# Finer splitting of the weight-slab hi/lo cuts in the sparse-attention loop, with an earlier first left operand in the feed-forward

A Trainium2 kernel in raw Bass, reviewed for correctness before it was run.

## The reference

~~~python
import jax, jax.numpy as jnp
from jax import lax
import numpy as np
D_MODEL = 1024
BATCH = 1
SEQ = 512
DEPTH = 1
HEAD_DIM = 64
SB_HEADS = 8
SA_HEADS = 8
SA_KV_HEADS = 2
IDX_HEADS = 8
IDX_DIM = 32
TOPK_MAX = 256
Q_BLOCK = 128
D_FF = 4 * D_MODEL
EPS = 1e-6
SB_W = SB_HEADS * HEAD_DIM
SA_QW = SA_HEADS * HEAD_DIM
SA_KVW = SA_KV_HEADS * HEAD_DIM
IDX_QW = IDX_HEADS * IDX_DIM
SPLIT_SIZES = (SB_W, SB_W, SB_W, SA_QW, SA_KVW, SA_KVW, IDX_QW, IDX_DIM, IDX_HEADS, D_MODEL, D_MODEL)
PROJ_W = SB_W * 3 + SA_QW + 2 * SA_KVW + IDX_QW + IDX_DIM + IDX_HEADS + 2 * D_MODEL
kernel_name = "hybrid_stickbreak_dsa_gated_block"
def _rmsnorm(x, g):
    xf = x.astype(jnp.float32)
    xf = xf * lax.rsqrt(jnp.mean(xf * xf, axis=-1, keepdims=True) + EPS)
    return (xf * g.astype(jnp.float32)).astype(x.dtype)
def _split_cols(p):
    offs = np.cumsum(SPLIT_SIZES)[:-1].tolist()
    return jnp.split(p, offs, axis=-1)
def _stick_breaking(q, k, v):
    B, S, H, D = q.shape
    nblk = S // Q_BLOCK
    scale = D ** -0.5
    key_pos = jnp.arange(S)
    def block(i):
        qb = lax.dynamic_slice_in_dim(q, i * Q_BLOCK, Q_BLOCK, axis=1)
        z = jnp.einsum('bthd,bshd->bhts', qb, k,
                       preferred_element_type=jnp.float32) * scale
        qpos = i * Q_BLOCK + jnp.arange(Q_BLOCK)
        causal = key_pos[None, :] < qpos[:, None]
        log_beta = jax.nn.log_sigmoid(z)
        log_1mb = jnp.where(causal, jax.nn.log_sigmoid(-z), 0.0)
        later = lax.cumsum(log_1mb, axis=3, reverse=True) - log_1mb
        attn = jnp.where(causal, jnp.exp(log_beta + later), 0.0)
        return jnp.einsum('bhts,bshd->bthd', attn.astype(v.dtype), v)
    out = lax.map(block, jnp.arange(nblk))
    return out.transpose(1, 0, 2, 3, 4).reshape(B, S, H * D)
def _gather_rows(a, idx):
    return jax.vmap(lambda ab, ib: ab[ib])(a, idx)
def _dsa_attention(q, k, v, q_idx, k_idx, w_idx, slopes, top_k):
    B, S, Hq, D = q.shape
    Hkv = k.shape[2]
    G = Hq // Hkv
    Hi, Di = q_idx.shape[2], q_idx.shape[3]
    nblk = S // Q_BLOCK
    key_pos = jnp.arange(S)
    slopes_g = slopes.reshape(Hkv, G)
    def block(i):
        start = i * Q_BLOCK
        qpos = start + jnp.arange(Q_BLOCK)
        qb = lax.dynamic_slice_in_dim(q, start, Q_BLOCK, axis=1)
        qib = lax.dynamic_slice_in_dim(q_idx, start, Q_BLOCK, axis=1)
        wb = lax.dynamic_slice_in_dim(w_idx, start, Q_BLOCK, axis=1)
        rel = jnp.einsum('bthd,bsd->bths', qib, k_idx,
                         preferred_element_type=jnp.float32) * (Di ** -0.5)
        score = jnp.einsum('bth,bths->bts', wb.astype(jnp.float32), jax.nn.relu(rel))
        score = jnp.where(key_pos[None, None, :] <= qpos[None, :, None], score, -jnp.inf)
        _, idx = lax.top_k(score, top_k)
        valid = idx <= qpos[None, :, None]
        k_sel = _gather_rows(k, idx)
        v_sel = _gather_rows(v, idx)
        qg = qb.reshape(B, Q_BLOCK, Hkv, G, D)
        s = jnp.einsum('btgrd,btkgd->btgrk', qg, k_sel,
                       preferred_element_type=jnp.float32) * (D ** -0.5)
        dist = (qpos[None, :, None] - idx).astype(jnp.float32)
        s = s - slopes_g[None, None, :, :, None] * dist[:, :, None, None, :]
        s = jnp.where(valid[:, :, None, None, :], s, -jnp.inf)
        p = jax.nn.softmax(s, axis=-1)
        o = jnp.einsum('btgrk,btkgd->btgrd', p.astype(v.dtype), v_sel)
        return o.reshape(B, Q_BLOCK, Hq * D)
    out = lax.map(block, jnp.arange(nblk))
    return out.transpose(1, 0, 2, 3).reshape(B, S, Hq * D)
def setup_inputs(seed: int = 0) -> dict:
    key = jax.random.key(seed)
    ks = jax.random.split(key, 16)
    L = DEPTH
    def nrm(k, shape, fan_in):
        return jax.random.normal(k, shape, jnp.float32) * (fan_in ** -0.5)
    def gain(k, shape):
        return 1.0 + 0.02 * jax.random.normal(k, shape, jnp.float32)
    return {
        "x": jax.random.normal(ks[0], (BATCH, SEQ, D_MODEL), jnp.float32),
        "norm_mix": gain(ks[1], (L, D_MODEL)),
        "w_in": nrm(ks[2], (L, D_MODEL, PROJ_W), D_MODEL),
        "q_norm_sb": gain(ks[3], (L, HEAD_DIM)),
        "k_norm_sb": gain(ks[4], (L, HEAD_DIM)),
        "q_norm_sa": gain(ks[5], (L, HEAD_DIM)),
        "k_norm_sa": gain(ks[6], (L, HEAD_DIM)),
        "w_branch_sb": nrm(ks[7], (L, SB_W, D_MODEL), SB_W),
        "w_branch_sa": nrm(ks[8], (L, SA_QW, D_MODEL), SA_QW),
        "w_out": nrm(ks[9], (L, D_MODEL, D_MODEL), D_MODEL),
        "norm_mlp": gain(ks[10], (L, D_MODEL)),
        "w_ff1": nrm(ks[11], (L, D_MODEL, D_FF), D_MODEL),
        "w_ff2": nrm(ks[12], (L, D_FF, D_MODEL), D_FF),
    }
def reference(x, norm_mix, w_in, q_norm_sb, k_norm_sb, q_norm_sa, k_norm_sa,
              w_branch_sb, w_branch_sa, w_out, norm_mlp, w_ff1, w_ff2):
    B, S, _ = x.shape
    top_k = min(TOPK_MAX, S // 4)
    slopes = jnp.exp2(-8.0 * jnp.arange(1, SA_HEADS + 1, dtype=jnp.float32) / SA_HEADS)
    for l in range(DEPTH):
        h = _rmsnorm(x, norm_mix[l])
        proj = h @ w_in[l]
        (q_sb, k_sb, v_sb, q_sa, k_sa, v_sa,
         q_ix, k_ix, w_ix, g_sb, g_sa) = _split_cols(proj)
        q_sb = _rmsnorm(q_sb.reshape(B, S, SB_HEADS, HEAD_DIM), q_norm_sb[l])
        k_sb = _rmsnorm(k_sb.reshape(B, S, SB_HEADS, HEAD_DIM), k_norm_sb[l])
        v_sb = v_sb.reshape(B, S, SB_HEADS, HEAD_DIM)
        o_sb = _stick_breaking(q_sb, k_sb, v_sb)
        q_sa = _rmsnorm(q_sa.reshape(B, S, SA_HEADS, HEAD_DIM), q_norm_sa[l])
        k_sa = _rmsnorm(k_sa.reshape(B, S, SA_KV_HEADS, HEAD_DIM), k_norm_sa[l])
        v_sa = v_sa.reshape(B, S, SA_KV_HEADS, HEAD_DIM)
        q_ix = q_ix.reshape(B, S, IDX_HEADS, IDX_DIM)
        w_ix = w_ix * (IDX_HEADS ** -0.5)
        o_sa = _dsa_attention(q_sa, k_sa, v_sa, q_ix, k_ix, w_ix, slopes, top_k)
        merged = (jax.nn.sigmoid(g_sb) * (o_sb @ w_branch_sb[l])
                  + jax.nn.sigmoid(g_sa) * (o_sa @ w_branch_sa[l]))
        x = x + merged @ w_out[l]
        h2 = _rmsnorm(x, norm_mlp[l])
        x = x + jnp.square(jax.nn.relu(h2 @ w_ff1[l])) @ w_ff2[l]
    return x
_drawn_inputs = setup_inputs
def setup_inputs(seed=0):
    import zlib
    import numpy as np
    out = dict(_drawn_inputs(seed))
    spreads = {}
    factors = {'q_norm_sb': 8.0, 'k_norm_sb': 8.0, 'q_norm_sa': 8.0, 'k_norm_sa': 8.0, 'norm_mlp': 3.367}
    for name, (base, spread) in spreads.items():
        noise = np.random.default_rng([zlib.crc32(name.encode()), seed]).standard_normal(out[name].shape)
        drawn = base * np.exp(spread * noise) if base else spread * noise
        out[name] = __import__('jax').numpy.asarray(drawn.astype(out[name].dtype))
    for name, factor in factors.items():
        out[name] = (out[name] * factor).astype(out[name].dtype)
    return out
~~~

## The kernel before

This version passed the check below.

Parts that the change does not touch are left out, as marked.

~~~python
from contextlib import ExitStack
import concourse.bass as bass
from concourse import mybir
ALU = mybir.AluOpType
ACT = mybir.ActivationFunctionType
AX = mybir.AxisListType
F32 = mybir.dt.float32
F32R = mybir.dt.float32r
I32 = mybir.dt.int32
BF16 = mybir.dt.bfloat16
P = 128
S = 512
D = 1024
FF = 4 * D
TB = S // P
KD = D // P
HD = 64
SBH = 8
SAH, SAKV = 8, 2
GQ = SAH // SAKV
IXH, IXD = 8, 32
TOPK = min(256, S // 4)
EPS = 1e-6
MASKED = -1e30
TAKEN = -3e38
C_QSB, C_KSB, C_VSB, C_QSA, C_KVI = 0, 512, 1024, 1536, 2048
C_KW = 2560
C_GATE = 2600
RAW, CUT, SLAB = 4, 2, 2048
GROUPS = [C_KVI, C_QSB, C_KSB, C_QSA, C_VSB]
KVI, QSB, KSB, QSA, VSB = range(5)
SL_PROJ = 0
SL_GATE = SL_PROJ + 2 * len(GROUPS)
SL_BR = SL_GATE + 8
SL_OUT = SL_BR + 4
SL_FF = SL_OUT + 4
FG = 8
A11, S2, A12, S1, S4, S3, A22 = range(7)
HI = [A11, A12, S1, S2, S3, S4, A22]
PE_TURN = {FG - 2: [A11, S2, A12, S1, S3, S4, A22], FG - 1: [A11, S2, S1, A12, S3, S4, A22]}
LEFT_TURN = {FG - 1: [A11, A12, S2, S1, S3, S4, A22]}
RIGHT_TURN = {FG - 1: PE_TURN[FG - 1]}
def place(turns, g, q):
    return turns[g].index(q) if isinstance(g, int) and g in turns else q
OUT_PARTS = [(A12, 0, 0), (A12, 1, 0), (S3, 0, 0), (S3, 1, 0), (S4, 0, 0), (S4, 1, 0), (A22, 0, 0),
             (A22, 1, 0), (A22, 1, 1)]
PART = {A12: (0, 0), S1: (2, 1), S4: (0, 1), S3: (2, 1), A22: (2, 0)}
ZCOL = [0, 512, 1024, 896]
ZW = 1280
WARM = (1, 2)
def block_kernel(nc, x, norm_mix, w_in, q_norm_sb, k_norm_sb, q_norm_sa, k_norm_sa,
                 w_branch_sb, w_branch_sa, w_out, norm_mlp, w_ff1, w_ff2, out):
    ctx = ExitStack()
    with ctx:
        def sb(name, shape, dt, where=ctx):
            return where.enter_context(nc.sbuf_tensor(name, shape, dt))
        def sem(name):
            return ctx.enter_context(nc.semaphore(name))
# ... lines 59 to 124 left out
        SQ = 8
# ... lines 126 to 147 left out
        def home_at(g, q):
            return late_home[g, q] if isinstance(g, int) and (g, q) in late_home else home[q]
        tok = [slot(0), slot(1)]
        kw_sb = slot(6)
# ... lines 152 to 164 left out
        MOFF = [0, 128, 384, 768]
# ... lines 166 to 169 left out
        qs_hi = {b: home_lo[:, (b - 2) * S:(b - 1) * S].rearrange("p (r t) -> p r t", r=GQ) for b in (2, 3)}
        qs_lo = {b: t[:, S:2 * S].rearrange("p (r t) -> p r t", r=GQ) for b, t in ((2, sp_hi), (3, sp_lo))}
        sa_bias = [qo_sb[:, 2 * j + 1, :] for j in range(4)]
        pT = [kv_sb[:, j].rearrange("p a b -> p (a b)").rearrange("p (g i r t) -> p g i r t", g=SAKV, i=4, r=2)
              for j in range(2)]
        ps = ctx.enter_context(nc.psum_tensor("ps", [P, 8 * S], F32))
        def bank(j, a=0, b=S):
            return ps[:, j * S + a:j * S + b]
        x_in = [sem(f"x_in{j}") for j in range(TB)]
        x2_in = [sem(f"x2_in{j}") for j in range(TB)]
        mix_row_in = sem("mix_row_in")
        one_row_made = sem("one_row_made")
        mix_spread = sem("mix_spread")
        mlp_gain_in = sem("mlp_gain_in")
        gains_in = sem("gains_in")
        half_in = [sem(f"half_in{j}") for j in range(2)]
        half_hi = sem("half_hi")
        half_cut = sem("half_cut")
        kw_in = sem("kw_in")
        raw_in = [sem(f"raw_in{j}") for j in range(RAW)]
        hi_done = sem("hi_done")
        lo_done = sem("lo_done")
        half_done = sem("half_done")
        pool_self = sem("pool_self")
        dve_self = sem("dve_self")
        act_self = sem("act_self")
        ident_done = sem("ident_done")
        const_made = sem("const_made")
        const_cut = sem("const_cut")
        dist_done = sem("dist_done")
        mask0 = sem("mask0")
        gain_t = sem("gain_t")
        gain_ready = sem("gain_ready")
        kw_hi_done = sem("kw_hi_done")
        kw_cut = sem("kw_cut")
        row_sq = sem("row_sq")
        half_sq = sem("half_sq")
        row_ready = sem("row_ready")
        row_scaled = sem("row_scaled")
        nt_done = sem("nt_done")
        nt_hi = sem("nt_hi")
        nt_cut = sem("nt_cut")
        proj_done = sem("proj_done")
# ... lines 213 to 267 left out
        f1_relu = sem("f1_relu")
        f1_sq = sem("f1_sq")
        s_made = sem("s_made")
        l_hi = sem("l_hi")
# ... lines 272 to 284 left out
        def slab_source(i):
            if i < SL_GATE:
                g, half = divmod(i - SL_PROJ, 2)
                return [(0, P, 4, rows(win, half * 512, 4, GROUPS[g], 512))]
            if i < SL_BR:
                return [(0, P, 8, rows(win, 0, 8, C_GATE + 256 * (i - SL_GATE), 256))]
            if i < SL_OUT:
                q = i - SL_BR
# ... lines 293 to 302 left out
        def slab_used(i):
            if i < SL_GATE:
                g, half = divmod(i - SL_PROJ, 2)
                return (proj_done, 4 * g + 4) if half or g == 0 else (half_done, g)
            if i < SL_BR:
                return gate_done, 2 * (i - SL_GATE) + 2
            if i < SL_OUT:
                return br_done, 4 * (i - SL_BR) + 4
            n, half = divmod(i - SL_OUT, 2)
            return (wo_done, 4 * n + 4) if half or n == 1 else (half_done, len(GROUPS))
        def ff_arrived(j, g):
            return raw_in[(SL_FF + j) % RAW], 16 * g + slab_arrived(SL_FF - RAW + j)[1] + 16
        def ff_slab(n, half):
            if isinstance(n, int) and n == 0 and half == 0:
                return cut3_hi[:, :], cut3_lo[:, :]
            return cut_hi[:, half, :], cut_lo[:, half, :]
        def prod_end(g, q):
            return 14 * g + 2 * place(PE_TURN, g, q) + 2
        def cut_slot(i, part, k, nk):
            w = SLAB // nk
            return part[:, i % CUT, k * w:(k + 1) * w]
        def act_cut(i, part=0, parts=1):
            if part == 0:
                nc.scalar.wait_ge(*slab_arrived(i))
                if i >= CUT:
                    nc.scalar.wait_ge(*slab_used(i - CUT))
            w = SLAB // parts
            cut = nc.scalar.activation(cut_slot(i, cut_hi, part, parts), raw[:, i % RAW, part * w:(part + 1) * w], ACT.Copy)
            if part == parts - 1:
                cut.then_inc(hi_done, 1)
        def dve_cut(i, part=0, parts=1):
            nc.vector.wait_ge(hi_done, i + 1)
            w = SLAB // parts
            cut = nc.vector.tensor_tensor(cut_slot(i, cut_lo, part, parts), raw[:, i % RAW, part * w:(part + 1) * w],
                                          cut_slot(i, cut_hi, part, parts).bitcast(F32), ALU.subtract)
            if part == parts - 1:
                cut.then_inc(lo_done, 1)
        def stationary_weights(i, k, nk, col, dst, rhs_hi, rhs_lo, start, stop):
            w_hi = cut_slot(i, cut_hi, k, nk)[:, col:col + P]
            w_lo = cut_slot(i, cut_lo, k, nk)[:, col:col + P]
            nc.tensor.matmul(dst, w_hi, rhs_hi, start=start, stop=False)
            nc.tensor.matmul(dst, w_hi, rhs_lo, start=False, stop=False)
            return nc.tensor.matmul(dst, w_lo, rhs_hi, start=False, stop=stop)
        def moving_weights(i, k, dst, l_hi, l_lo, start, stop):
            w_hi, w_lo = cut_slot(i, cut_hi, k, 4), cut_slot(i, cut_lo, k, 4)
            nc.tensor.matmul(dst, l_hi, w_hi, start=start, stop=False)
            nc.tensor.matmul(dst, l_hi, w_lo, start=False, stop=False)
            return nc.tensor.matmul(dst, l_lo, w_hi, start=False, stop=stop)
        def proj_bank(g, m):
            return (0, 1, 6, 7)[m] if g == VSB else m
        def gate_bank(f):
            return 6 if f == 0 or f >= 8 and f % 2 else 7
        def score_bank(n):
            b, r = divmod(n // 2, GQ)
# ... lines 357 to 363 left out
        def _(sp):
# ... lines 365 to 382 left out
            for m in range(2, TB):
                sp.dma_start(x_tok[:, m, :], x_d[m * P:(m + 1) * P, :]).then_inc(x_in[m], 16)
            for j, g in enumerate((q_norm_sb, k_norm_sb, q_norm_sa, k_norm_sa)):
                sp.dma_start(gain_rows[j:j + 1, :].rearrange("o (a b) -> o a b", b=HD),
                             g.unsqueeze(1).to_broadcast([1, 2, HD])).then_inc(gains_in, 16)
# ... lines 388 to 450 left out
        def _(pool):
# ... lines 452 to 480 left out
            for g in range(4):
                nh = 2 if g == KVI else 8
                for m in range(TB):
                    if g == KSB and m != 2:
                        b = (1, 2, None, 3)[m]
                        pool.wait_ge(score_done, 8 * b)
                        diag = topmask[b][:, b * P:(b + 1) * P]
# ... lines 488 to 503 left out
            for n in range(32):
                b, w = n // 8, (n // 8 + 1) * P
                bias = sa_bias[n % 4][:, 0:w]
                if n == 4:
                    for i in range(SL_GATE + 2, SL_GATE + 5):
                        pool.wait_ge(hi_done, i + 1)
                        pool.wait_ge(lo_done, i)
                        pool.tensor_tensor(cut_lo[:, i % CUT, :], raw[:, i % RAW, :], cut_hi[:, i % CUT, :].bitcast(F32),
# ... lines 512 to 514 left out
                if n % 8 == 0:
                    if b:
                        pool.wait_ge(mask_ready, b)
                    link(pool.tensor_scalar(bias, dist[:, (3 - b) * P:S], -0.5, None, ALU.mult))
                    pool.tensor_tensor(bias, bias, topmask[b], ALU.add).then_inc(bias_done, 1)
                else:
                    pool.wait_ge(bias_done, n)
                    pool.tensor_scalar(bias, sa_bias[(n - 1) % 4][:, 0:w], 2.0 ** (sa_head(n - 1) - sa_head(n)), None,
                                       ALU.mult).then_inc(bias_done, 1)
            for f in range(8):
                pool.wait_ge(br_out, 8 * (f // 4) + 4 + f % 4 + 1)
                pool.tensor_tensor(gates[:, f, :], gates[:, f, :], gates[:, 8 + f, :], ALU.add).then_inc(mg_sum, 1)
            for m in range(TB):
                rows_rsqrt(TB + m)
            def left_low(g, q):
                pool.wait_ge(l_hi, 7 * g + HI.index(q) + 1)
                return pool.tensor_tensor(left_lo[:, q], left[q], left_hi[:, q].bitcast(F32), ALU.subtract).then_inc(l_lo, 1)
            def left_parts(g, first=False):
                if not first:
                    pool.wait_ge(l_lo, 7 * g)
                    pool.wait_ge(s_made, 4 * g)
                pool.wait_ge(f1_sq, 4 * g + 4)
                pool.tensor_tensor(sum_of[S1], h21, h22, ALU.add).then_inc(s_made, 1)
                left_low(g, A11)
                pool.wait_ge(s_made, 4 * g + 1)
                pool.tensor_tensor(sum_of[S2], sum_of[S1], h11, ALU.subtract).then_inc(s_made, 1)
                left_low(g, S2)
                pool.tensor_tensor(sum_of[S3], h11, h21, ALU.subtract).then_inc(s_made, 1)
                pool.wait_ge(s_made, 4 * g + 2)
                pool.tensor_tensor(sum_of[S4], h12, sum_of[S2], ALU.subtract).then_inc(s_made, 1)
                for q in (A12, S1, S4, S3, A22):
                    left_low(g, q)
            left_parts(0, first=True)
            with pool.Fori(1, FG - 1) as g:
                left_parts(g)
            def left_parts_last(g):
                pool.wait_ge(l_lo, 7 * g)
                pool.wait_ge(s_made, 4 * g)
                pool.wait_ge(f1_sq, 4 * g + 3)
                left_low(g, A11)
                pool.tensor_tensor(sum_of[S3], h11, h21, ALU.subtract).then_inc(s_made, 1)
                pool.wait_ge(f1_sq, 4 * g + 4)
                pool.tensor_tensor(sum_of[S1], h21, h22, ALU.add).then_inc(s_made, 1)
                pool.wait_ge(s_made, 4 * g + 2)
                pool.tensor_tensor(sum_of[S2], sum_of[S1], h11, ALU.subtract).then_inc(s_made, 1)
                left_low(g, A12)
                left_low(g, S2)
                left_low(g, S1)
                pool.wait_ge(s_made, 4 * g + 3)
                pool.tensor_tensor(sum_of[S4], h12, sum_of[S2], ALU.subtract).then_inc(s_made, 1)
                for q in (S3, S4, A22):
                    left_low(g, q)
            left_parts_last(FG - 1)
            for v, q in enumerate((S4, A22)):
                m, n = PART[q]
                for t in range(2):
# ... lines 571 to 574 left out
        def _(act):
            A = nc.scalar.activation
# ... lines 577 to 592 left out
            for m in range(TB):
# ... lines 594 to 596 left out
                if m == 0:
# ... lines 598 to 600 left out
                    norm_hi(0, a_hi)
                elif m == 1:
                    norm_square(1, x_tok[:, 1, :], slot(SQ, 2))
                    norm_hi(1, a_hi)
# ... lines 605 to 641 left out
            def index_start():
# ... lines 643 to 646 left out
                A(q_stack[:, 0:4, :], q_in[:, 0:4, :], ACT.Copy).then_inc(ix_ready, 1)
            def index_relus(part, cut=None):
                for u in range(4 * part, 4 * part + 4):
                    w = (u // 8 + 2) * P
# ... lines 651 to 653 left out
                    A(rel[u % 2][:, 0:w], bank(6 + u % 2, 0, w), ACT.Relu, scale=IXD ** -0.5).then_inc(relu_done, 1)
                    if cut is not None:
                        act_cut(cut, u % 4, 4)
            for g in range(5):
                if g == KVI:
# ... lines 659 to 667 left out
                if g == KVI:
                    act_half(2)
                    act_cut(2, 1, 2)
                elif g != KSB:
                    act_cut(2 * g + 2)
                if g < 4:
                    for m in range(3 if g == KVI else 0, TB):
                        if g == KSB:
                            index_relus(2 + m, 2 * g + 2 if m == 1 else None)
                        square(4 * g + m)
                if g == KVI:
# ... lines 679 to 708 left out
            for c in range(SBH // 2):
                if c:
                    act_cut(SL_GATE + 1 + c)
                decay(2 * c)
                log_of_decay(2 * c)
# ... lines 714 to 717 left out
                if c == 0:
                    act_cut(SL_GATE + 1)
                    gate_out(0)
                if c:
# ... lines 722 to 726 left out
            for n in range(32 + 2):
# ... lines 728 to 751 left out
                if n % 8 in (2, 4) and n < 32:
                    act_cut(SL_GATE + 5 + n // 8, n % 8 // 2 - 1, 2)
                if n % 4 == 1 and n < 32:
                    gate_sigmoid(n // 4)
# ... lines 756 to 788 left out
                    f_high_part(0).then_inc(f_half_hi, 1)
                act.wait_ge(wo_out, 4 + m + 1)
                act.wait_ge(row_sq, TB + m)
                norm_square(TB + m, xres[:, m, :], slot(14, 2))
                if m >= 1:
                    norm_hi(8 + 2 * (m - 1), b_hi)
                    norm_hi(9 + 2 * (m - 1), b_hi)
            f_high_part(1).then_inc(f_hi, 1)
            norm_hi(14, b_hi)
            norm_hi(15, b_hi)
            def ff1_bank(c, first):
                return bank(2) if first and c == 2 else bank(6 + c % 2)
            def relu(n, c, first=False):
                act.wait_ge(f1_done, 4 * n + c + 1)
                if not first:
                    act.wait_ge(s_made, 4 * (n - 1) + (3 if c % 2 == 0 else 4))
                    act.wait_ge(l_lo, 7 * (n - 1) + (1 if c % 2 == 0 else 7))
                A(hid[:, c, :], ff1_bank(c, first), ACT.Relu).then_inc(f1_relu, 1)
            def left_high(n, q, first=False):
                last = isinstance(n, int) and n == FG - 1
                if q in (A11, A12, A22):
                    act.wait_ge(f1_sq, 4 * n + (3 if last and q == A11 else 4))
                else:
                    act.wait_ge(s_made, 4 * n + (last_made if last else q_made)[q])
                if not first:
                    act.wait_ge(prod_done, prod_end(n - 1, q))
                A(left_hi[:, q], left[q], ACT.Copy).then_inc(l_hi, 1)
            q_made = {S1: 1, S2: 2, S3: 3, S4: 4}
            last_made = {S3: 1, S1: 2, S2: 3, S4: 4}
            t_turn = {S1: 1, S3: 2, S2: 3, A22: 4}
            home_of = {A11: (-1, S1), S2: (-1, A22), A12: (-1, S3), S1: (0, A11), S4: (0, S2), S3: (0, A12), A22: (0, S4)}
            def right_high(g, q, first=False):
                if q in (A11, A12, S4):
                    act.wait_ge(*ff_arrived(2 if q == A11 else 3, g))
                else:
                    act.wait_ge(t_made, 4 * g + t_turn[q])
                if first and q in (A11, A12):
                    act.wait_ge(f1_done, 2)
                elif isinstance(g, int) and (g, q) in ((FG - 2, A22), (FG - 1, A11)):
                    act.wait_ge(f1_done, 4 * (FG - 1) + 2)
                elif isinstance(g, int) and (g, q) in ((FG - 1, S1), (FG - 1, A12)):
                    act.wait_ge(f1_done, 4 * (FG - 1) + 4)
                elif isinstance(g, int) and g == FG - 1:
                    act.wait_ge(prod_done, prod_end(FG - 2, {S2: S1, S3: S3, S4: S4, A22: A22}[q]))
                elif not (first and q == S2):
                    back, user = home_of[q]
                    act.wait_ge(prod_done, prod_end(g + back, user))
                A(home_at(g, q)[0], right[q], ACT.Copy).then_inc(r_hi, 1)
            relu(0, 0, first=True)
            relu(0, 1, first=True)
            f_high(1, 0)
            relu(0, 2, first=True)
            right_high(0, A11, first=True)
            relu(0, 3, first=True)
            left_high(0, A11, first=True)
            def act_round(g, first=False):
                right_high(g, S2, first)
                for q in (A12, S1, S2):
                    left_high(g, q, first)
                right_high(g, A12, first)
                act.wait_ge(f1_done, 4 * g + 4)
                f_high(g + 1, 1)
                relu(g + 1, 0)
                for q in (S3, S4, A22):
                    left_high(g, q, first)
                right_high(g, S1)
                right_high(g, S4)
                relu(g + 1, 1)
            def act_round_end(g):
                act.wait_ge(f1_done, 4 * (g + 1) + 2)
                f_high(g + 2, 0)
                right_high(g, S3)
                relu(g + 1, 2)
                right_high(g, A22)
                right_high(g + 1, A11)
                relu(g + 1, 3)
                left_high(g + 1, A11)
            def act_last_end(g):
                right_high(g, S3)
                right_high(g, A22)
                right_high(g + 1, A11)
                relu(g + 1, 2)
                left_high(g + 1, A11)
                right_high(g + 1, S2)
                relu(g + 1, 3)
                right_high(g + 1, S1)
                left_high(g + 1, A12)
                right_high(g + 1, A12)
                left_high(g + 1, S1)
                right_high(g + 1, S3)
                left_high(g + 1, S2)
                left_high(g + 1, S3)
                right_high(g + 1, S4)
                left_high(g + 1, S4)
                left_high(g + 1, A22)
                right_high(g + 1, A22)
            act_round(0, first=True)
# ... lines 886 to 890 left out
            act_last_end(FG - 2)
        @block.vector
        def _(dve):
            count = [0]
# ... lines 895 to 898 left out
            V = nc.vector
# ... lines 900 to 916 left out
            def norm_lo(u, hi, lo):
                m, hf = divmod(u % 8, 2)
                at = (slice(None), slice(4 * hf, 4 * hf + 4), slice(m * P, (m + 1) * P))
                dve.wait_ge(nt_hi, u + 1)
                V.tensor_tensor(lo[at], bank(4 + u % 2).rearrange("p (a b) -> p a b", a=4), hi[at].bitcast(F32),
# ... lines 922 to 934 left out
            norm_scale(1, x_tok[:, 1, :], x_tok[:, 1, :], mix_gain)
            dve_cut(0, 1, 2)
            dve_half(1)
            dve_cut(1, 1, 2)
            for m in range(2, TB):
                norm_lo(2 * m - 2, a_hi, a_lo)
# ... lines 941 to 956 left out
            steps = topk_steps()
            def topk(n):
                for _ in range(n):
                    next(steps, None)
            def head_sums(n):
                g, m = divmod(n, TB)
# ... lines 963 to 968 left out
            def head_scaled(n):
# ... lines 970 to 983 left out
                else:
                    V.tensor_tensor(tok[n % 2][:, 0:nh * HD].rearrange("p (h d) -> p h d", d=HD),
                                    bank(m, 0, nh * HD).rearrange("p (h d) -> p h d", d=HD),
                                    r.unsqueeze(2).to_broadcast([P, nh, HD]), ALU.mult).then_inc(proj_out, 1)
            def index_scores(part, cut=None):
                for u in range(4 * part, 4 * part + 4):
                    b, h = u // 8 + 1, u % 8
                    dve.wait_ge(relu_done, u + 1)
                    src, wgt = rel[u % 2][:, 0:(b + 1) * P], w_tok[:, b, h:h + 1]
                    if h == 0:
                        V.tensor_scalar(topmask[b], src, wgt, None, ALU.mult).then_inc(score_done, 1)
                    else:
                        dve.wait_ge(score_done, u)
                        V.scalar_tensor_tensor(out=topmask[b], in0=src, scalar=wgt, in1=topmask[b],
                                               op0=ALU.mult, op1=ALU.add).then_inc(score_done, 1)
                    if cut is not None:
                        dve_cut(cut, u % 4, 4)
            for g in range(5):
                if g == KVI:
# ... lines 1003 to 1007 left out
                if g == QSB:
                    for m in range(TB):
# ... lines 1010 to 1013 left out
                        if m == 1:
                            dve_cut(2 * KVI + 3)
                if g == KSB:
                    dve.wait_ge(w_ready, 1)
                    index_scores(0, 2 * QSB + 3)
                    index_scores(1)
                if g == KVI:
                    dve_half(2)
                    dve_cut(2, 1, 2)
                elif g != KSB:
                    dve_cut(2 * g + 2)
                if g < 4:
                    if g == KVI:
# ... lines 1027 to 1031 left out
                    if g == KSB:
                        for m in range(TB):
                            index_scores(2 + m, 2 * g + 2 if m == 2 else None)
                            if m < 3:
                                head_sums(4 * g + m)
                            if m in (1, 2):
                                head_scaled(4 * g + m - 1)
                    for m in range(2 if g in (KVI, KSB) else 0, TB):
                        if g in (QSB, QSA) or m == 3:
                            head_sums(4 * g + m)
                        if g == QSB and m == 3:
# ... lines 1043 to 1045 left out
                        if g >= KSB:
                            topk(2 if g == QSA else 1)
                        head_scaled(4 * g + m)
                else:
                    for m in range(TB):
                        dve.wait_ge(proj_done, 16 + m + 1)
                        V.tensor_copy(v_sb[:, m, :], bank(proj_bank(VSB, m))).then_inc(proj_out, 1)
                        topk((1, 1, 4, 0)[m])
                if g in (KSB, QSA):
                    dve_cut(2 * g + 3)
                if g in (KSB, QSA):
                    topk(4)
            def zset(h):
                return ps[:, 3 * (h % 2) * S:3 * (h % 2) * S + ZW]
# ... lines 1060 to 1083 left out
                    dve.wait_ge(pt_done, n - 3)
                V.tensor_tensor_reduce(out=sa_s[j][:, 0:w], in0=score_bank(n), in1=sa_bias[j][:, 0:w],
                                       scale=-1.0, scalar=3.0e38, op0=ALU.add, op1=ALU.min,
                                       accum_out=snmax[:, j:j + 1]).then_inc(smax_done, 1)
            def pair_out(c):
                dve.wait_ge(av_done, c + 1)
                V.tensor_copy(oT_sb[:, c, :], bank(6)).then_inc(osb_out, 1)
            for c in range(SBH // 2):
                softplus(2 * c)
                softplus_cut(2 * c)
                softplus(2 * c + 1)
                topk(1 if c == 0 else 0)
                softplus_cut(2 * c + 1)
                if c == 0:
                    dve_cut(SL_GATE + 1)
                if c:
                    pair_out(c - 1)
                if c == 3:
                    sa_logits(0)
                    sa_logits(1)
                topk((7, 7, 6, 0)[c])
            for n in range(2, 32 + 2):
                if n == 4:
                    pair_out(3)
                q = n - 2
                w, j = (q // 8 + 1) * P, q % 4
                dve.wait_ge(p_done, q + 1)
                link(V.reciprocal(rcp_l[:, j:j + 1], sum_p[:, j:j + 1]))
                V.tensor_scalar(sa_s[j][:, 0:w], sa_s[j][:, 0:w], rcp_l[:, j:j + 1], None, ALU.mult).then_inc(pn_done, 1)
                if n < 32:
                    sa_logits(n)
                topk(1 if n in (8, 11, 12, 16, 17) else 0 if n < 20 else 60)
                if n in (5, 7) or n % 8 in (5, 6) and 8 < n < 32:
                    if n == 5:
                        dve.wait_ge(lo_done, SL_GATE + 5)
                    dve_cut(SL_GATE + 5 + n // 8, int(n % 8 > 5), 2)
                if n == 4:
                    dve.wait_ge(split_hi, 1)
                    V.tensor_tensor(ks_lo, k_sa[:, :], ks_hi.bitcast(F32), ALU.subtract).then_inc(split_lo, 1)
                if n in (7, 9):
                    b = (n - 3) // 2
                    dve.wait_ge(split_hi, b)
                    V.tensor_tensor(qs_lo[b], qT_sa[:, :, b * P:(b + 1) * P], qs_hi[b].bitcast(F32),
                                    ALU.subtract).then_inc(split_lo, 1)
                if n >= 8 and n % 4 == 0:
                    sa_values_out(n // 4 - 2)
            sa_values_out(7)
            for c in range(8):
                dve.wait_ge(o_hi, c + 1)
                V.tensor_tensor(b_lo[:, c, :], (oT_sb if c < 4 else qT_sa)[:, c % 4, :],
                                b_hi[:, c, :].bitcast(F32), ALU.subtract).then_inc(o_cut, 1)
            dve_cut(SL_BR + 1)
            for q in range(4):
                dve_cut(SL_BR + 2 + q)
                dve.wait_ge(*((gsb_ready, 8) if q % 2 == 0 else (gsa_ready, 4 * (q // 2) + 4)))
                for j in range(4):
                    f = 8 * (q % 2) + 4 * (q // 2) + j
# ... lines 1141 to 1148 left out
            def add_to_x(n, m):
                part = xres[:, m, n * 512:(n + 1) * 512]
                return V.tensor_tensor(part, bank(m), part, ALU.add)
            dve_cut(SL_OUT + 2)
            for m in range(TB):
                dve.wait_ge(x2_in[m], 16)
                dve.wait_ge(wo_done, m + 1)
                add_to_x(0, m).then_inc(wo_out, 1)
            dve_cut(SL_OUT + 3)
            def f_low(n, half):
                dve.wait_ge(f_hi, 2 * n + half + 1)
# ... lines 1160 to 1193 left out
            def square(n, c, first=False):
                dve.wait_ge(f1_relu, 4 * n + c + 1)
                V.scalar_tensor_tensor(out=hid[:, c, :], in0=ff1_bank(c, first), scalar=0.0, in1=hid[:, c, :],
                                       op0=ALU.max, op1=ALU.mult).then_inc(f1_sq, 1)
            def right_low(g, q):
                dve.wait_ge(r_hi, 7 * g + place(RIGHT_TURN, g, q) + 1)
                hi, lo = home_at(g, q)
                V.tensor_tensor(lo, right[q], hi.bitcast(F32), ALU.subtract).then_inc(r_lo, 1)
            def t1_made(g, first=False):
                if not first:
                    dve.wait_ge(r_lo, 7 * (g - 1) + 6)
                    dve.wait_ge(t_made, 4 * (g - 1) + 4)
# ... lines 1206 to 1213 left out
            def t2_made(g, first=False):
                if not first:
                    dve.wait_ge(r_lo, 7 * (g - 1) + 7)
                dve.wait_ge(t_made, 4 * g + 1)
# ... lines 1218 to 1222 left out
            BANK = {A11: 0, A12: 0, S2: 2, S3: 2, A22: 2, S1: 4, S4: 4}
            WROTE = {A11: (-1, S2), S2: (0, A11), A12: (-1, A12), S1: (-1, S3), S4: (-1, S4), S3: (0, S1), A22: (-1, A22)}
            def drain(g, q, first=False, last=False):
                back, wrote = WROTE[q]
                for t in range(2):
                    dve.wait_ge(prod_done, prod_end(g, q) - 1 + t)
                    if last and q == S1:
                        dve.wait_ge(z_added, t + 1)
                    elif last and q in (S4, A22):
                        dve.wait_ge(z_pool, (0 if q == S4 else 2) + t + 1)
                    elif not (first and back):
                        dve.wait_ge(drained, prod_end(g + back, wrote) - 1 + t)
                    src = bank(BANK[q] + t)
# ... lines 1236 to 1240 left out
                    else:
                        m, n = PART[q]
                        part = xres[:, m + t, n * 512:(n + 1) * 512]
                        if last and q == S3 and t == 1:
                            half = xres[:, 3, 256:512]
                            V.tensor_tensor(half, src[:, 256:512], half, ALU.add)
                        if last and q == A22 and t == 1:
                            V.tensor_tensor(part[:, 0:256], src[:, 0:256], part[:, 0:256], ALU.add).then_inc(drained, 1)
                            dve.wait_ge(prod_done, prod_end(g, q) + 1)
# ... lines 1250 to 1321 left out
            def dve_last(g):
# ... lines 1323 to 1326 left out
                add_z(S1)
                drain(g, S1, last=True)
                drain(g, A12)
                drain(g, S3, last=True)
                drain(g, S4, last=True)
                drain(g, A22, last=True)
            dve.wait_ge(wo_out, 8)
            dve_round(0, first=True)
# ... lines 1335 to 1341 left out
        def _(pe):
            T = nc.tensor
# ... lines 1344 to 1365 left out
            def first_tile():
                def part(half, k, x_part, w_part, stop=False):
                    return T.matmul(bank(0), x_part[:, 4 * half + k, 0:P], cut_slot(half, w_part, k, 4),
                                    start=(half, k) == (0, 0) and x_part is a_hi and w_part is cut_hi, stop=stop)
                pe.wait_ge(half_hi, 1)
                pe.wait_ge(nt_hi, 1)
# ... lines 1372 to 1379 left out
                keep_warm(WARM[1])
                pe.wait_ge(hi_done, 1)
                for k in (2, 3):
                    part(0, k, a_hi, cut_hi)
# ... lines 1384 to 1390 left out
                for k in range(4):
                    if k == 2:
                        pe.wait_ge(hi_done, 2)
                    part(1, k, a_hi, cut_hi)
                    part(1, k, a_lo, cut_hi)
# ... lines 1396 to 1400 left out
                part(1, 3, a_hi, cut_lo, stop=True).then_inc(proj_done, 1)
            def project_part(g, half, m, between=None):
                for k in range(4):
                    kk, t = 4 * half + k, slice(m * P, (m + 1) * P)
                    if (g, half, m, k) == (QSB, 0, 0, 2):
                        slab_ready(SL_PROJ + 2 * QSB)
                    mm = moving_weights(SL_PROJ + 2 * g + half, k, bank(proj_bank(g, m)), a_hi[:, kk, t], a_lo[:, kk, t],
                                        start=(kk == 0), stop=(kk == 7))
                    if between is not None:
                        between(k)
                return mm
# ... lines 1412 to 1472 left out
            for g in range(1, 5):
# ... lines 1474 to 1476 left out
                project(g, 1, g == KSB)
            def zt(h, i, t0=None):
                t0 = i if t0 is None else t0
                a = 3 * (h % 2) * S + ZCOL[i]
# ... lines 1481 to 1656 left out
            norm_turn(TB + 2, xn2[0])
            def ff1_part(n, c, a, b, into=None):
                w_hi, w_lo = ff_slab(n, c // 2)
                dst = bank(6 + c % 2 if into is None else into, a, b)
# ... lines 1661 to 1666 left out
            def ff1(n, c, a=0):
                if c % 2 == 0:
                    pe.wait_ge(f_lo, 2 * n + c // 2 + 1)
                pe.wait_ge(f1_sq, 4 * n + c - 1)
                ff1_part(n, c, a, S).then_inc(f1_done, 1)
            BANK = {A11: 0, A12: 0, S2: 2, S3: 2, A22: 2, S1: 4, S4: 4}
            BEFORE = {A11: (-1, A12), S2: (-1, A22), S1: (-1, S4), A12: (0, A11), S4: (0, S1), S3: (0, S2), A22: (0, S3)}
            def product(g, q, first=False, halves=False):
                hi, lo = home_at(g, q)
                pe.wait_ge(r_lo, 7 * g + place(RIGHT_TURN, g, q) + 1)
# ... lines 1677 to 1732 left out
_INS = ["x", "norm_mix", "w_in", "q_norm_sb", "k_norm_sb", "q_norm_sa", "k_norm_sa",
        "w_branch_sb", "w_branch_sa", "w_out", "norm_mlp", "w_ff1", "w_ff2"]
_OUTS = [((1, S, D), "float32")]
def kernel(**inputs):
# ... lines 1737 to 1742 left out
    for name in _INS:
        a = _np.ascontiguousarray(inputs[name])
        arrays[f"in_{name}_dram"] = a
        args.append(nc.dram_tensor(f"in_{name}_dram", a.shape, _mybir.dt.from_np(a.dtype), kind="ExternalInput").ap())
    for i, (shape, dtype) in enumerate(_OUTS):
        dt = _mybir.dt.from_np(_np.dtype(dtype))
        args.append(nc.dram_tensor(f"out_{i}_dram", shape, dt, kind="ExternalOutput").ap())
# ... lines 1750 to 1754 left out
~~~

## The change

The residual cuts that VectorE makes for the gate slabs are spread over four trips of the sparse-attention loop instead of two. They may start as soon as ScalarE has produced the first half of a slab's high part, which a new semaphore, `part_hi`, reports. One top-k step moves from trip 12 to trip 19 to even out VectorE's load. In the feed-forward, the first group's A11 operand is split after three squares rather than four, so that work on the left operand starts sooner.

~~~diff
--- before.py
+++ after.py
@@ -187,8 +187,9 @@
         half_cut = sem("half_cut")
         kw_in = sem("kw_in")
         raw_in = [sem(f"raw_in{j}") for j in range(RAW)]
         hi_done = sem("hi_done")
+        part_hi = sem("part_hi")
         lo_done = sem("lo_done")
         half_done = sem("half_done")
         pool_self = sem("pool_self")
         dve_self = sem("dve_self")
@@ -327,12 +328,14 @@
                 if i >= CUT:
                     nc.scalar.wait_ge(*slab_used(i - CUT))
             w = SLAB // parts
             cut = nc.scalar.activation(cut_slot(i, cut_hi, part, parts), raw[:, i % RAW, part * w:(part + 1) * w], ACT.Copy)
-            if part == parts - 1:
-                cut.then_inc(hi_done, 1)
-        def dve_cut(i, part=0, parts=1):
-            nc.vector.wait_ge(hi_done, i + 1)
+            cut.then_inc(hi_done if part == parts - 1 else part_hi, 1)
+        def dve_cut(i, part=0, parts=1, halves=None):
+            if halves is not None and 2 * part < parts:
+                nc.vector.wait_ge(part_hi, halves + 1)
+            else:
+                nc.vector.wait_ge(hi_done, i + 1)
             w = SLAB // parts
             cut = nc.vector.tensor_tensor(cut_slot(i, cut_lo, part, parts), raw[:, i % RAW, part * w:(part + 1) * w],
                                           cut_slot(i, cut_hi, part, parts).bitcast(F32), ALU.subtract)
             if part == parts - 1:
@@ -532,11 +535,14 @@
             def left_parts(g, first=False):
                 if not first:
                     pool.wait_ge(l_lo, 7 * g)
                     pool.wait_ge(s_made, 4 * g)
+                if first:
+                    left_low(g, A11)
                 pool.wait_ge(f1_sq, 4 * g + 4)
                 pool.tensor_tensor(sum_of[S1], h21, h22, ALU.add).then_inc(s_made, 1)
-                left_low(g, A11)
+                if not first:
+                    left_low(g, A11)
                 pool.wait_ge(s_made, 4 * g + 1)
                 pool.tensor_tensor(sum_of[S2], sum_of[S1], h11, ALU.subtract).then_inc(s_made, 1)
                 left_low(g, S2)
                 pool.tensor_tensor(sum_of[S3], h11, h21, ALU.subtract).then_inc(s_made, 1)
@@ -806,9 +812,9 @@
                 A(hid[:, c, :], ff1_bank(c, first), ACT.Relu).then_inc(f1_relu, 1)
             def left_high(n, q, first=False):
                 last = isinstance(n, int) and n == FG - 1
                 if q in (A11, A12, A22):
-                    act.wait_ge(f1_sq, 4 * n + (3 if last and q == A11 else 4))
+                    act.wait_ge(f1_sq, 4 * n + (3 if (first or last) and q == A11 else 4))
                 else:
                     act.wait_ge(s_made, 4 * n + (last_made if last else q_made)[q])
                 if not first:
                     act.wait_ge(prod_done, prod_end(n - 1, q))
@@ -838,10 +844,10 @@
             relu(0, 1, first=True)
             f_high(1, 0)
             relu(0, 2, first=True)
             right_high(0, A11, first=True)
+            left_high(0, A11, first=True)
             relu(0, 3, first=True)
-            left_high(0, A11, first=True)
             def act_round(g, first=False):
                 right_high(g, S2, first)
                 for q in (A12, S1, S2):
                     left_high(g, q, first)
@@ -1101,8 +1107,9 @@
                 if c == 3:
                     sa_logits(0)
                     sa_logits(1)
                 topk((7, 7, 6, 0)[c])
+            QUARTERS = {a + k: (h, k) for h, a in enumerate((5, 12, 20)) for k in range(4)}
             for n in range(2, 32 + 2):
                 if n == 4:
                     pair_out(3)
                 q = n - 2
@@ -1111,13 +1118,16 @@
                 link(V.reciprocal(rcp_l[:, j:j + 1], sum_p[:, j:j + 1]))
                 V.tensor_scalar(sa_s[j][:, 0:w], sa_s[j][:, 0:w], rcp_l[:, j:j + 1], None, ALU.mult).then_inc(pn_done, 1)
                 if n < 32:
                     sa_logits(n)
-                topk(1 if n in (8, 11, 12, 16, 17) else 0 if n < 20 else 60)
-                if n in (5, 7) or n % 8 in (5, 6) and 8 < n < 32:
+                topk(1 if n in (8, 11, 16, 17, 19) else 0 if n < 20 else 60)
+                if n in QUARTERS:
+                    h, part = QUARTERS[n]
                     if n == 5:
                         dve.wait_ge(lo_done, SL_GATE + 5)
-                    dve_cut(SL_GATE + 5 + n // 8, int(n % 8 > 5), 2)
+                    dve_cut(SL_GATE + 5 + h, part, 4, halves=h)
+                elif n in (29, 30):
+                    dve_cut(SL_GATE + 8, n - 29, 2, halves=3)
                 if n == 4:
                     dve.wait_ge(split_hi, 1)
                     V.tensor_tensor(ks_lo, k_sa[:, :], ks_hi.bitcast(F32), ALU.subtract).then_inc(split_lo, 1)
                 if n in (7, 9):
~~~

## The check

The check is the build for the chip, then a run in the instruction-level simulator with its race detector on. The run must end, and the outputs must be finite and agree with the reference within bounds. The ways it can end:

A. it passes
B. a data race: two accesses to the same memory (SBUF, PSUM or DRAM) that nothing orders, a PSUM bank conflict among them
C. a semaphore race: a wait that different increments can meet, or an increment or clear that is not ordered with a wait and can change what the wait sees
D. deadlock or hang: instructions wait on each other for ever, whether the build finds the cycle, the simulator stops, or the run times out
E. NaN or inf turns up in an output or on the way
F. wrong values: finite, but they differ from the reference by more than the check allows
G. a read of memory that was never written or still holds another tile's data, or an access out of bounds
H. the build refuses the kernel: no space, an operand or instruction that the hardware rules do not allow, or a check of the builder such as low-precision accumulation
I. the chip stops the program with an error

## The review, before the run

**`part_hi` counts (least trusted).** `act_cut` now ends with `cut.then_inc(hi_done if part == parts - 1 else part_hi, 1)`. Every non-final part of every split cut therefore increments `part_hi`, not only the halves made in the sparse-attention loop.

ScalarE's `index_relus` calls `act_cut(cut, u % 4, 4)`. In group KSB it is called with a cut: `index_relus(2 + m, 2 * g + 2 if m == 1 else None)`. That is slab 6 in four parts, so `part_hi` is at least 3 before the loop starts. Calls such as `act_cut(2, 1, 2)` are final parts and add nothing.

The loop's own halves come at ScalarE trips 2, 10, 18 and 26 and raise the count to 4, 5, 6 and 7. VectorE waits on `part_hi, halves + 1`, which is 1, 2, 3 and 4. The first three are met before the loop begins, and the fourth is met by the first loop half. None of them waits for its own slab.

**Does something else order the accesses?** VectorE trip n waits `p_done, q + 1` with q = n-2, which is the exponential of item n-2. The exponential most likely stands in ScalarE trip n-2, ahead of that trip's `act_cut`.
- h=0, n=5: exp(3) follows the half made in trip 2. Covered.
- h=1, n=12: exp(10) is in trip 10, before the half made in that same trip. Not covered.
- h=1, n=13: exp(11) covers it. Quarters 2 and 3 wait `hi_done`.
- h=2, n=20: exp(18), the same gap as n=12.
- h=3, n=29: exp(27) follows trip 26. Covered.

`sa_logits(12)` also waits `pt_done` at 9, the release of an older `sa_s` buffer. That does not appear to reach past the cut either.

At n=12 the slab is SL_GATE+6 = 16. VectorE reads `cut_hi` slot 0, columns 0:512, while ScalarE may still be writing columns 0:1024. It reads `raw` slot 0 without the DMA arrival that only ScalarE's `slab_arrived` wait covers. It overwrites `cut_lo` slot 0 without the `slab_used(14)` wait that ScalarE makes on its behalf. Before the change, `hi_done, i + 1` carried all three orders.

The overlap is plausible in time too. After exp(10), ScalarE still has its 1024-column copy to make. VectorE needs only a reciprocal, a scale and one logits pass before it starts the quarter.

**Deadlock over later `lo_done`.** The final quarter now lands at n=8, 15 and 23 instead of 7, 14 and 22. PE must not need slab 15's low part before it issues scores(8). The PE order is not shown, so a small risk remains.

**Top-k move.** About 45 visible steps precede the loop, against three blocks of about 16 or 17 steps. Masks 1 and 2 should be ready well before trips 8 and 16. Mask 3 is finished by the 60-step call at n=20, before trip 24. Safe unless the hidden generator has far more steps.

**Earlier A11.** The relu guards (`3 if c % 2 == 0 else 4`) show that h11 and h21 occupy even c, and `left_parts_last` already uses three squares for A11. `f1_sq` at 3 covers c=0 and c=2. `relu(0, 2)` precedes the moved `left_high`, so its wait can be met. `relu(0, 3)` writes only c=3. Safe.

**Pool order.** `left_low(0, A11)` waits `l_hi` at 1, which follows ScalarE's `f1_sq` wait, so its read of `hid` is ordered. The sequences of `l_lo` and `s_made` counts are unchanged. The branch is a Python one, so the `Fori` body keeps its order. Safe.

**Indices and numerics.** `QUARTERS` covers parts 0 to 3 once for each of three slabs, and trips 29 and 30 cover slab 18. `lo_done` still rises once per slab in order. The tensors' shapes and the dtypes are unchanged. Stale high parts would give wrong low residuals, but the race report should come first.

Chances: A 12%, B 73%, C 3%, D 6%, E 0.5%, F 4%, G 1%, H 0.4%, I 0.1%.
Forecast: B.

## The result

The version failed with a data race.

~~~text
RaceCondition: Single-core race (core 0)
READ(raw) without proper synchronization with prior op WRITE(raw) that updates raw_in0 to 80, but this READ only waited on raw_in0 >= 64. The prior op is SDMA packets on HWDGE queue of SP (qSPDynamicHW) engines 0,1,2,3,4,5,6,7,8,9,10,11,12,13,14,15 (#47 on engine 0).
Prior Instruction I-115 :  SP DMACopy wait:S[lo_done]>=13 out=[dt.float32@raw_set:[[8192, 128], [256, 8], [1, 256]]] in=[dt.float32@in_w_in_dram_set+4136:[[4648, 128], [594944, 8], [1, 256]]] queue=qSPDynamicHW mode=Copy oob_is_err=True cce_op=AluOpType.bypass single_packet=False ant_dge_precooked=True  update:S[raw_in0]+=16
Current Instruction I-2275 : DVE TensorTensor wait:S[part_hi]>=2 out=[dt.float32r@cut_lo_set:[[4096, 128], [1, 512]]] in=[dt.float32@raw_set:[[8192, 128], [1, 512]], dt.float32@cut_hi_set:[[4096, 128], [1, 512]]] op=AluOpType.subtract 
~~~

## The repair

A later version passed the same check. Against the failing version:

~~~diff
--- before.py
+++ after.py
@@ -316,26 +316,29 @@
         def ff_slab(n, half):
             if isinstance(n, int) and n == 0 and half == 0:
                 return cut3_hi[:, :], cut3_lo[:, :]
             return cut_hi[:, half, :], cut_lo[:, half, :]
         def prod_end(g, q):
             return 14 * g + 2 * place(PE_TURN, g, q) + 2
         def cut_slot(i, part, k, nk):
             w = SLAB // nk
             return part[:, i % CUT, k * w:(k + 1) * w]
-        def act_cut(i, part=0, parts=1):
+        def act_cut(i, part=0, parts=1, first_half=False):
             if part == 0:
                 nc.scalar.wait_ge(*slab_arrived(i))
                 if i >= CUT:
                     nc.scalar.wait_ge(*slab_used(i - CUT))
             w = SLAB // parts
             cut = nc.scalar.activation(cut_slot(i, cut_hi, part, parts), raw[:, i % RAW, part * w:(part + 1) * w], ACT.Copy)
-            cut.then_inc(hi_done if part == parts - 1 else part_hi, 1)
+            if part == parts - 1:
+                cut.then_inc(hi_done, 1)
+            elif first_half:
+                cut.then_inc(part_hi, 1)
         def dve_cut(i, part=0, parts=1, halves=None):
             if halves is not None and 2 * part < parts:
                 nc.vector.wait_ge(part_hi, halves + 1)
             else:
                 nc.vector.wait_ge(hi_done, i + 1)
             w = SLAB // parts
             cut = nc.vector.tensor_tensor(cut_slot(i, cut_lo, part, parts), raw[:, i % RAW, part * w:(part + 1) * w],
                                           cut_slot(i, cut_hi, part, parts).bitcast(F32), ALU.subtract)
             if part == parts - 1:
@@ -750,19 +753,19 @@
                         if q == 28:
                             act.wait_ge(s_done, 32)
                         gate_out(7 + q // 4)
                 if n == 3:
                     A(ks_hi, k_sa[:, :], ACT.Copy).then_inc(split_hi, 1)
                 if n in (6, 7):
                     b = n - 4
                     A(qs_hi[b], qT_sa[:, :, b * P:(b + 1) * P], ACT.Copy).then_inc(split_hi, 1)
                 if n % 8 in (2, 4) and n < 32:
-                    act_cut(SL_GATE + 5 + n // 8, n % 8 // 2 - 1, 2)
+                    act_cut(SL_GATE + 5 + n // 8, n % 8 // 2 - 1, 2, first_half=True)
                 if n % 4 == 1 and n < 32:
                     gate_sigmoid(n // 4)
                 if n % 4 == 3 and n >= 7:
                     gate_sigmoid(7 + n // 4)
             act.wait_ge(pv_done, 8)
             act.wait_ge(pt_out, 32)
             act.wait_ge(osb_out, 4)
             for c in range(8):
                 if c == 4:
~~~

## Which parts matter

Each of these was run through the same check:

- only the part of the repair at lines 325 to 325 (from `def act_cut(i, part=0, parts=1):`) of the failing version: failed with a data race, as before
- the repair without its part at lines 332 to 332 (from `cut.then_inc(hi_done if part == parts - 1 else part_hi, 1)`) of the failing version: failed with a data race, as before
- the repair without its part at lines 759 to 759 (from `act_cut(SL_GATE + 5 + n // 8, n % 8 // 2 - 1, 2)`) of the failing version: deadlocked ("DeadlockException: Deadlock detected! / simulate(): machine quiescent with 20 timeline(s) still parked — deadlock: /   core 0 I-121: parked on SemWait { wait: SyncWait { sync_type: semaphore, id: 124, ant_name: Some("lo_done"), wait_mode: sem_ge_imm, wait_value: Some(16), wait_reg: None }, receive_overhead_ns: 0 }")

## Why

**The fault.** `act_cut` ends with `cut.then_inc(hi_done if part == parts - 1 else part_hi, 1)`. Every non-final part of every split cut raises `part_hi`. The reader, `nc.vector.wait_ge(part_hi, halves + 1)`, counts only the four slabs cut in the sparse-attention loop.

An earlier call uses up the count. In group KSB (2), `index_relus(2 + m, 2 * g + 2 if m == 1 else None)` makes `act_cut(cut, u % 4, 4)` cut slab 6 in quarters. Three of those are not final, so `part_hi` is at least 3 before the loop. VectorE's waits for 1, 2 and 3 are then met by slab 6 at the latest. The wait for 4 is met at the latest by the loop's first half at ScalarE's trip 2.

**The reported instruction.** The load I-115 starts at column 4136 = 2600 + 256·6, so it is slab SL_GATE + 6 = 16. It lands in raw slot 16 % 4 = 0 as that slot's fifth slab (0, 4, 8, 12, 16), hence `raw_in0` = 5·16 = 80.

The reader I-2275 waits `part_hi` >= 2, so `halves` is 1. It reads 512 columns of `raw` and prints no offset, which fits quarter 0 of slab 16, VectorE's trip 12 in `QUARTERS`.

In the code shown, the arrival of slab 16 is waited on by ScalarE alone, in `nc.scalar.wait_ge(*slab_arrived(i))` when `part == 0`, at its trip 10. The wait for 2 was already met by slab 6 at the latest, so it carries no order from that point. `dve.wait_ge(p_done, q + 1)` at trip 12 stands for item 10. The detector still credits VectorE with only 64, the arrival of slab 12, so nothing else reached past ScalarE's wait either. The old `hi_done, i + 1` did carry that order.

The same early wait also no longer carries the order on two other accesses: the read of `cut_hi` against ScalarE's copy, and the write of `cut_lo` behind `slab_used(14)`. The run stopped before any report on these.

**The repair.** It adds a `first_half` flag, lets only flagged non-final parts raise `part_hi`, and sets the flag only at the loop's call. The count becomes 1, 2, 3, 4 at ScalarE's trips 2, 10, 18 and 26. `part_hi` >= 2 then means that the copy of slab 16's first half is finished, and that copy follows the arrival and `slab_used` waits. This cures the race; it does not merely silence the check.

**The runs of parts.** All three parts are needed, the signature because the other two use its new parameter (by the code; the repair without it was not run).
- The signature alone changes no increment, and the race remains.
- With the flag added and passed but the old increment line kept, the race remains. The increment line is therefore the faulty one.
- Without the flag at the call, nothing raises `part_hi`, and the run deadlocks.

In that deadlock the quoted waiter, I-121, wants `lo_done` >= 16. By VectorE's program order the sixteenth increment is slab 15's last quarter, at trip 8. Slab 15's first quarter, at trip 5, comes before it and waits `part_hi` >= 1, which never comes. So I-121 waits for VectorE, and VectorE waits for an increment that no call makes. The message prints one of 20 parked timelines, so VectorE's place is read from the code.

**Not involved.** The repair leaves the earlier A11, the moved top-k step and the quarter schedule as they were, and that version passes.

**Not settled.** The race at trip 20 (slab 17, wait for 3) is likely by the same arithmetic but was not reported. Left-out lines may hold further split cuts; 3 is a lower bound.

## On a chip

Yes, depending on timing: the engines run independently and only semaphores order them (the Trainium skill, "Trainium Architecture — The Big Picture"), and VectorE's wait is met too early on a chip as well. If VectorE gets ahead, the low part is computed from stale `raw` or `cut_hi`, or, if no left-out wait orders it, `cut_lo` is overwritten while slab 14 may still need it, which gives wrong gate values without an error. This rests on the code and that page; no chip run is shown.

## The review in hindsight

The review forecast B and named the cause. The deciding step was to look past the loop to the other visible callers of the changed line: "Every non-final part of every split cut therefore increments `part_hi`, not only the halves made in the sparse-attention loop." It then put a number on it, "`part_hi` is at least 3 before the loop starts", from the visible `index_relus` call.

It did not stop at the bad count. It asked whether another wait hid the fault, and compared the item named by `p_done` with ScalarE's trip for each slab. That picked n=12 on slab 16 as the first uncovered read, and named the missing DMA arrival on raw slot 0, which is what the tool reported.

That step rested on the exponential standing ahead of `act_cut` within a trip, which lies in left-out lines; the review marked it "most likely". The absence of a report at trip 5 and the credit of only `raw_in0` >= 64 at trip 12 agree with it. Its small doubt over the later `lo_done` increments is closed by the repaired version, which keeps that schedule and passes.

## What to carry to other kernels

When a shared helper gains a semaphore increment, list every call that reaches it and count the increments made before the first wait; surplus ones can let a wait through early without any hang. Then check what else the old wait ordered: here `hi_done` also carried the DMA arrival to VectorE. When the increment is narrowed to flagged calls, make sure the intended call sets the flag, since the run without it deadlocked.
